# Rewrite of the output-projection and second-norm stage (`stage_join`): inline split, per-token-tile scheduling and work moved between engines

A Trainium2 kernel in raw Bass, reviewed for correctness before it was run.

## The reference

~~~python
import math
import jax, jax.numpy as jnp
from jax import lax
import numpy as np
D_MODEL = 1024
BATCH = 1
SEQ = 512
DEPTH = 1
MIX_WIDTH = D_MODEL
ATTN_WIDTH = D_MODEL // 2
HGRN_WIDTH = MIX_WIDTH - ATTN_WIDTH
DIFF_HEADS = 4
DIFF_VDIM = ATTN_WIDTH // DIFF_HEADS
DIFF_QK = DIFF_VDIM // 2
Q_BLOCK = 128
HGRN_HEADS = 4
HGRN_DIM = HGRN_WIDTH // HGRN_HEADS
HGRN_CHUNK = 64
PEER_HEADS = 8
N_KEYS = 128
N_EXPERTS = N_KEYS * N_KEYS
PEER_TOPK = 16
PEER_QDIM = 256
PEER_QHALF = PEER_QDIM // 2
PEER_TOKEN_BLOCK = 128
N_MOD = 6
EPS = 1e-6
SPLIT_SIZES = [DIFF_HEADS * 2 * DIFF_QK, DIFF_HEADS * 2 * DIFF_QK, ATTN_WIDTH,
               HGRN_WIDTH, HGRN_WIDTH, HGRN_WIDTH, HGRN_WIDTH]
IN_COLS = sum(SPLIT_SIZES)
SPLIT_POINTS = [int(v) for v in np.cumsum(SPLIT_SIZES)[:-1]]
kernel_name = "hybrid_diffattn_hgrn2_peer_block"
def rmsnorm(x, g):
    xf = x.astype(jnp.float32)
    y = xf * lax.rsqrt(jnp.mean(xf * xf, axis=-1, keepdims=True) + EPS)
    return (y * g.astype(jnp.float32)).astype(x.dtype)
def diff_attention(q, k, v, lam):
    B, H, _, S, d = q.shape
    nblk = S // Q_BLOCK
    scale = 1.0 / math.sqrt(d)
    qb = q.reshape(B, H, 2, nblk, Q_BLOCK, d).transpose(3, 0, 1, 2, 4, 5)
    kpos = jnp.arange(S)
    vf = v.astype(jnp.float32)
    def one_block(args):
        qi, i = args
        s = jnp.einsum('bhjqd,bhjkd->bhjqk', qi, k).astype(jnp.float32) * scale
        qpos = i * Q_BLOCK + jnp.arange(Q_BLOCK)
        mask = kpos[None, :] <= qpos[:, None]
        s = jnp.where(mask, s, -jnp.inf)
        p = jax.nn.softmax(s, axis=-1)
        a = p[:, :, 0] - lam * p[:, :, 1]
        return jnp.einsum('bhqk,bhkv->bhqv', a, vf)
    out = lax.map(one_block, (qb, jnp.arange(nblk)))
    return out.transpose(1, 2, 0, 3, 4).reshape(B, H, S, v.shape[-1])
def hgrn2_chunkwise(q, k, v, logf):
    B, H, S, dk = q.shape
    dv = v.shape[-1]
    C = HGRN_CHUNK
    n = S // C
    def to_chunks(t):
        return t.reshape(B, H, n, C, t.shape[-1]).transpose(2, 0, 1, 3, 4)
    qc, kc, vc, gc = to_chunks(q), to_chunks(k), to_chunks(v.astype(jnp.float32)), to_chunks(logf)
    bc = jnp.cumsum(gc, axis=-2)
    causal = jnp.tril(jnp.ones((C, C), dtype=bool))[..., None]
    def step(state, inp):
        q_, k_, v_, b_ = inp
        diff = b_[..., :, None, :] - b_[..., None, :, :]
        decay = jnp.exp(jnp.where(causal, diff, -jnp.inf))
        attn = jnp.einsum('bhtk,bhtsk,bhsk->bhts', q_, decay, k_)
        o_intra = jnp.einsum('bhts,bhsv->bhtv', attn, v_)
        o_inter = jnp.einsum('bhtk,bhkv->bhtv', q_ * jnp.exp(b_), state)
        b_last = b_[..., -1:, :]
        new_state = (jnp.exp(b_last[..., 0, :])[..., None] * state
                     + jnp.einsum('bhsk,bhsv->bhkv', k_ * jnp.exp(b_last - b_), v_))
        return new_state, o_intra + o_inter
    state0 = jnp.zeros((B, H, dk, dv), jnp.float32)
    _, ys = lax.scan(step, state0, (qc, kc, vc, bc))
    return ys.transpose(1, 2, 0, 3, 4).reshape(B, H, S, dv)
def hybrid_mixer(h, w_in, lam_qk, g_diff_sub, lb, g_hgrn_out, w_out, lam_init):
    B, S, _ = h.shape
    proj = h @ w_in
    aq, ak, av, hq, hf, hi, hg = jnp.split(proj, SPLIT_POINTS, axis=-1)
    aq = aq.reshape(B, S, DIFF_HEADS, 2, DIFF_QK).transpose(0, 2, 3, 1, 4)
    ak = ak.reshape(B, S, DIFF_HEADS, 2, DIFF_QK).transpose(0, 2, 3, 1, 4)
    av = av.reshape(B, S, DIFF_HEADS, DIFF_VDIM).transpose(0, 2, 1, 3)
    lq = lam_qk.astype(jnp.float32)
    lam = jnp.exp(jnp.sum(lq[0] * lq[1])) - jnp.exp(jnp.sum(lq[2] * lq[3])) + lam_init
    ao = diff_attention(aq, ak, av, lam)
    ao = rmsnorm(ao, g_diff_sub) * (1.0 - lam_init)
    ao = ao.transpose(0, 2, 1, 3).reshape(B, S, ATTN_WIDTH)
    def heads(t):
        return t.reshape(B, S, HGRN_HEADS, HGRN_DIM).transpose(0, 2, 1, 3)
    lbf = lb.astype(jnp.float32)
    f = lbf + (1.0 - lbf) * jax.nn.sigmoid(hf.astype(jnp.float32))
    logf = jnp.log(f)
    kk = 1.0 - f
    qh = jax.nn.silu(hq.astype(jnp.float32))
    ho = hgrn2_chunkwise(heads(qh), heads(kk), heads(hi), heads(logf))
    ho = rmsnorm(ho, g_hgrn_out).transpose(0, 2, 1, 3).reshape(B, S, HGRN_WIDTH)
    ho = ho * jax.nn.silu(hg.astype(jnp.float32))
    cat = jnp.concatenate([ao.astype(jnp.float32), ho], axis=-1).astype(h.dtype)
    return cat @ w_out
def peer(h, w_pq, sub_keys, expert_u, expert_v):
    B, S, D = h.shape
    q = (h @ w_pq).reshape(B, S, PEER_HEADS, 2, PEER_QHALF)
    s = jnp.einsum('bshjd,hjnd->bshjn', q, sub_keys).astype(jnp.float32)
    v1, i1 = lax.top_k(s[..., 0, :], PEER_TOPK)
    v2, i2 = lax.top_k(s[..., 1, :], PEER_TOPK)
    cand = (v1[..., :, None] + v2[..., None, :]).reshape(B, S, PEER_HEADS, PEER_TOPK * PEER_TOPK)
    cidx = (i1[..., :, None] * N_KEYS + i2[..., None, :]).reshape(B, S, PEER_HEADS, PEER_TOPK * PEER_TOPK)
    top_s, pos = lax.top_k(cand, PEER_TOPK)
    idx = jnp.take_along_axis(cidx, pos, axis=-1)
    gate = jax.nn.softmax(top_s, axis=-1)
    T = B * S
    nb = T // PEER_TOKEN_BLOCK
    hb_all = h.reshape(nb, PEER_TOKEN_BLOCK, D)
    ib_all = idx.reshape(nb, PEER_TOKEN_BLOCK, PEER_HEADS * PEER_TOPK)
    gb_all = gate.reshape(nb, PEER_TOKEN_BLOCK, PEER_HEADS * PEER_TOPK)
    def one_block(args):
        hb, ib, gb = args
        u = jnp.take(expert_u, ib, axis=0)
        a = jnp.einsum('tkd,td->tk', u, hb).astype(jnp.float32)
        w = gb * jax.nn.gelu(a, approximate=False)
        vsel = jnp.take(expert_v, ib, axis=0)
        return jnp.einsum('tk,tkd->td', w.astype(vsel.dtype), vsel)
    out = lax.map(one_block, (hb_all, ib_all, gb_all))
    return out.reshape(B, S, D)
def setup_inputs(seed: int = 0) -> dict:
    key = jax.random.key(seed)
    ks = jax.random.split(key, 20)
    f32 = jnp.float32
    D = D_MODEL
    nrm = lambda k, shp, s: jax.random.normal(k, shp, f32) * s
    gain = lambda k, shp: 1.0 + 0.02 * jax.random.normal(k, shp, f32)
    return {
        "x": nrm(ks[0], (BATCH, SEQ, D), 1.0),
        "c": nrm(ks[1], (BATCH, D), 1.0),
        "w_ada": nrm(ks[2], (DEPTH, D, N_MOD * D), 0.5 * D ** -0.5),
        "b_ada": nrm(ks[3], (DEPTH, N_MOD * D), 0.02),
        "g_pre_mix": gain(ks[4], (DEPTH, D)),
        "g_post_mix": gain(ks[5], (DEPTH, D)),
        "g_pre_ffn": gain(ks[6], (DEPTH, D)),
        "g_post_ffn": gain(ks[7], (DEPTH, D)),
        "w_in": nrm(ks[8], (DEPTH, D, IN_COLS), D ** -0.5),
        "lam_qk": nrm(ks[9], (DEPTH, 4, DIFF_QK), 0.1),
        "g_diff_sub": gain(ks[10], (DEPTH, DIFF_VDIM)),
        "lb_theta": nrm(ks[11], (DEPTH + 1, HGRN_WIDTH), 0.1),
        "g_hgrn_out": gain(ks[12], (DEPTH, HGRN_DIM)),
        "w_out": nrm(ks[13], (DEPTH, MIX_WIDTH, D), MIX_WIDTH ** -0.5),
        "w_pq": nrm(ks[14], (DEPTH, D, PEER_HEADS * PEER_QDIM), D ** -0.5),
        "sub_keys": nrm(ks[15], (DEPTH, PEER_HEADS, 2, N_KEYS, PEER_QHALF), PEER_QHALF ** -0.5),
        "expert_u": nrm(ks[16], (DEPTH, N_EXPERTS, D), D ** -0.5),
        "expert_v": nrm(ks[17], (DEPTH, N_EXPERTS, D), D ** -0.5),
    }
def reference(x, c, w_ada, b_ada, g_pre_mix, g_post_mix, g_pre_ffn, g_post_ffn, w_in, lam_qk,
              g_diff_sub, lb_theta, g_hgrn_out, w_out, w_pq, sub_keys, expert_u, expert_v):
    lb_all = jnp.cumsum(jax.nn.softmax(lb_theta.astype(jnp.float32), axis=0), axis=0)
    c_act = jax.nn.silu(c)
    for l in range(DEPTH):
        lam_init = 0.8 - 0.6 * math.exp(-0.3 * l)
        mod = (c_act @ w_ada[l] + b_ada[l])[:, None, :]
        sh1, sc1, gt1, sh2, sc2, gt2 = jnp.split(mod, N_MOD, axis=-1)
        h = rmsnorm(x, g_pre_mix[l]) * (1.0 + sc1) + sh1
        y = hybrid_mixer(h, w_in[l], lam_qk[l], g_diff_sub[l], lb_all[l], g_hgrn_out[l], w_out[l], lam_init)
        x = x + gt1 * rmsnorm(y, g_post_mix[l])
        h = rmsnorm(x, g_pre_ffn[l]) * (1.0 + sc2) + sh2
        y = peer(h, w_pq[l], sub_keys[l], expert_u[l], expert_v[l])
        x = x + gt2 * rmsnorm(y, g_post_ffn[l])
    return x
_drawn_inputs = setup_inputs
def setup_inputs(seed=0):
    import zlib
    import numpy as np
    out = dict(_drawn_inputs(seed))
    spreads = {}
    factors = {'g_post_ffn': 8.0, 'lam_qk': 3.484, 'lb_theta': 4.566, 'g_hgrn_out': 3.08}
    for name, (base, spread) in spreads.items():
        noise = np.random.default_rng([zlib.crc32(name.encode()), seed]).standard_normal(out[name].shape)
        drawn = base * np.exp(spread * noise) if base else spread * noise
        out[name] = __import__('jax').numpy.asarray(drawn.astype(out[name].dtype))
    for name, factor in factors.items():
        out[name] = (out[name] * factor).astype(out[name].dtype)
    return out
~~~

## The kernel before

This version passed the check below.

Parts that the change does not touch are left out, as marked.

~~~python
from contextlib import ExitStack
import concourse.bass as bass
from concourse import mybir
F32 = mybir.dt.float32
F32R = mybir.dt.float32r
BF16 = mybir.dt.bfloat16
U32 = mybir.dt.uint32
ALU = mybir.AluOpType
ACT = mybir.ActivationFunctionType
AX_X = mybir.AxisListType.X
P = 128
D = 1024
S = 512
TT = S // P
KC = D // P
HEADS = 4
HD = 128
QK = 64
W4 = HEADS * S
PH = 8
TOPK = 16
NKEY = 128
HJ = 2 * PH
LAM_INIT = 0.2
EPS = 1e-6
NEG = -1e30
LOWEST = -3.0e38
RAW = 4
SPLIT = (2, 4)
UNIT = 1024
JG = 4
GROUPS = NKEY // JG
TB = 32
DT = TT - 1
LONE = TT - DT
SD = DT * P
SO = LONE * P
NTB = SD // TB
SLOTS = PH * TOPK
FETCH = DT + RAW - 1
CHUNK_K = 16
KEPT = 28
ORDER = [(t, half) for t in range(DT, TT) for half in range(2)] + [(t, half) for half in range(2) for t in range(DT)]
# ... lines 44 to 63 left out
def build(nc, a):
    with ExitStack() as outer:
        m = Memory()
        def sb(name, shape, dt=F32, stack=outer):
            return stack.enter_context(nc.sbuf_tensor(name, shape, dt))
        def sem(name):
            return outer.enter_context(nc.semaphore(name))
        m.sb, m.sem = sb, sem
        m.psum = [outer.enter_context(nc.psum_tensor(f"bank{i}", [P, 512], F32)) for i in range(8)]
# ... lines 73 to 154 left out
PASSES = ((0, 0), (0, 1), (1, 0))
# ... lines 156 to 218 left out
ADA = 2
ADA_SLOTS = 4
ADA_PE = (0, 1, 6, 7)
PAIR = 2 * ADA
PAIRS_FIRST = (2, 4)
PAIRS_LATER = tuple(range(8, 24, 2))
PAIR_HALF = (0, 1, 0, 1, 0, 1, 0, 0)
PAIR_UNIT = (2, 4, 7, 10, 13, 16, 18, 22)
PAIR_BEFORE = (None, None, 0, 1, 2, 3, 4, 6)
# ... lines 228 to 295 left out
def stage_project(nc, a, m):
# ... lines 297 to 309 left out
    with ExitStack() as own:
# ... lines 311 to 381 left out
        def _(pool):
# ... lines 383 to 387 left out
            nc.gpsimd.memset(m.ones[:], 1.0).then_inc(const_ready, 1)
            nc.gpsimd.memset(m.eps[:], EPS).then_inc(const_ready, 1)
            nc.gpsimd.memset(m.zero[:], 0.0).then_inc(const_ready, 1)
            m.pool.then(pool, nc.gpsimd.memset(restart[:], 1.0))
            nc.gpsimd.memset(restart[:].rearrange("p (n c) -> p n c", c=CHUNK)[:, :, 0:1], 0.0
                             ).then_inc(restart_ready, 1)
        @block.scalar
        def _(act):
            act.wait_ge(const_ready, 3)
            act.wait_ge(small, 48)
            nc.scalar.activation(m.cact[:], m.cact[:], ACT.Silu).then_inc(c_ready, 1)
            norm_stats(nc, act, m, x, scratch[:], lambda e, t: e.wait_ge(x_landed[t], 16), stats)
            for dc in range(KC):
                act.wait_ge(transposed, dc + 1)
                nc.scalar.activation(xT[:, dc, :], m.psum[dc % 2][:], ACT.Copy).then_inc(bank_free, 1)
            for u in range(2):
                act.wait_ge(m.unit_landed[u], 16)
                nc.scalar.activation(hl[:, 0, u, :], raw[:, u, :], ACT.Copy).then_inc(m.unit_hi, 1)
            act.wait_ge(bank_free, KC)
            act.wait_ge(scale_ready, 1)
            for dc in range(KC):
                if dc % 2 == 0:
                    modulate(nc, m, xT[:, dc, :], xT[:, dc, :], True, 0, dc).then_inc(even_ready, 1)
                    act.wait_ge(even_ready, dc // 2 + 1)
                else:
                    act.wait_ge(odd_ready, dc // 2 + 1)
                nc.scalar.activation(m.actT[:, 0, dc, :], xT[:, dc, :], ACT.Copy).then_inc(hi_ready, 1)
            units_hi(nc, act, m, raw, hl, 0, 16, 2)
            units_hi(nc, act, m, raw, hl, 16, RAW)
            act.wait_ge(theta_diff, 1)
            nc.scalar.activation(m.lb[:, 0, :], theta[:, 0:HEADS], ACT.Sigmoid).then_inc(sig_ready, 1)
            act.wait_ge(m.unit_evac, 16)
            nc.scalar.activation(f, f, ACT.Sigmoid).then_inc(sig_ready, 1)
            nc.scalar.activation(q, q, ACT.Silu).then_inc(sig_ready, 1)
# ... lines 422 to 425 left out
            hg = m.projN[:, TT * S:2 * TT * S]
            act.wait_ge(m.unit_evac, 16 + 2 * TT)
            nc.scalar.activation(hg, hg, ACT.Silu)
        @block.vector
        def _(dve):
# ... lines 431 to 439 left out
            nc.vector.scalar_tensor_tensor(m.scale[:], m.mod[:, 8:16], 1.0, m.gains[:, 0, :],
                                           ALU.add, ALU.mult).then_inc(scale_ready, 1)
            dve.wait_ge(bank_free, KC)
            def modulate_odd(dc):
                nc.vector.tensor_scalar(xT[:, dc, :], xT[:, dc, :], m.scale[:, dc:dc + 1], m.mod[:, dc:dc + 1],
                                        ALU.mult, ALU.add).then_inc(odd_ready, 1)
            dve.wait_ge(scale_ready, 1)
            modulate_odd(1)
            modulate_odd(3)
            for dc in range(KC):
                dve.wait_ge(hi_ready, dc + 1)
                nc.vector.tensor_tensor(m.actT[:, 1, dc, :], xT[:, dc, :], m.actT[:, 0, dc, :].bitcast(F32),
                                        ALU.subtract).then_inc(piece_lo, 1)
                if dc < 2:
                    modulate_odd(2 * dc + 5)
# ... lines 455 to 464 left out
            nc.vector.tensor_tensor(theta[:, 0:HEADS], theta[:, 0:HEADS], theta[:, HEADS:2 * HEADS],
                                    ALU.subtract).then_inc(theta_diff, 1)
            def gates_of_recurrence(g):
                V = nc.vector
                if g == 0:
# ... lines 470 to 475 left out
                    dve.wait_ge(m.ada_dved, len(PAIRS_FIRST) + PAIR_HALF.index(1, 5) + 1)
                    V.tensor_scalar(m.kk, f, -1.0, 1.0, ALU.mult, ALU.add).then_inc(gate_ready, 1)
                elif g == 1:
                    dve.wait_ge(log_ready, 1)
# ... lines 480 to 484 left out
        def _(pe):
# ... lines 486 to 498 left out
            last.then_inc(first_summed, 1)
            pe.wait_ge(bank_free, KC)
            column_units_pe(nc, pe, m, hl, 0, 0, 16, piece_lo)
            row_units_pe(nc, pe, m, hl, 16, 16, 3)
    m.units, m.evacs = 28, 28
LEVELS = ("own", 8, 16, 32, 64)
OWN = 8
OWN_REF = 3
CHUNK = P
NCH = S // CHUNK
STEPS_A = HEADS * TT
LEVEL_AT = 8
LEVEL_END = LEVEL_AT + HEADS * len(LEVELS) // 2
ITEMS = {1: 0, 3: 1, 5: 2, 7: 3, 9: 4, 11: "kb"}
SLOT_E = (0, 0, 1, 0, 1)
SLOT_F = ((0, 1), (2, 2), (3, 3), (0, 0), (1, 1))
def stage_mix(nc, a, m):
    with ExitStack() as own:
# ... lines 517 to 526 left out
        E = m.wada[:, 0:2].rearrange("p s a k n -> p s (a k n)")
        F = sb("F", [P, 4, W4])
# ... lines 529 to 540 left out
        Z = sb("Z", [P, 2, 2])
# ... lines 542 to 637 left out
        def _(act):
            A = nc.scalar.activation
            act.wait_ge(lam_sums, 1)
            A(lams[:, 2:4], lams[:, 0:2], ACT.Exp).then_inc(lam_exps, 1)
            for n in range(STEPS_A + 2):
                if n < STEPS_A:
# ... lines 644 to 647 left out
                    for j in range(2):
                        A(prob[:, j, 0:k], m.psum[2 * (n % 2) + j][:, 0:k], ACT.Exp, bias=nbias[:, n % 2, j:j + 1],
                          scale=QK ** -0.5, accum_out=Z[:, n % 2, j:j + 1]).then_inc(probs_ready, 1)
                if n >= 2:
                    h, t = divmod(n - 2, TT)
                    act.wait_ge(attn_out, n - 1)
                    A(cat[:, t, h * HD:(h + 1) * HD], m.psum[5][:, 0:HD], ACT.Copy).then_inc(attn_read, 1)
                if 1 <= n <= STEPS_A:
                    k = ((n - 1) % TT + 1) * P
                    act.wait_ge(mixed_tr, n)
                    if n >= 3:
                        act.wait_ge(attn_out, n - 2)
                    A(mixedT[:, (n - 1) % 2, 0:k], m.psum[4][:, 0:k], ACT.Copy).then_inc(mixedT_ready, 1)
                if n >= 2:
                    act.wait_ge(attn_read, n - 1)
# ... lines 663 to 665 left out
                if item == 0:
                    act.wait_ge(diff_ready, 1)
                    m.act.then(act, A(E[:, 1, :], E[:, 0, :], ACT.Exp))
                    A(E[:, 0, :], E[:, 0, :], ACT.Exp, scale=-1.0).then_inc(exp_ready, 1)
                elif item == "kb":
                    act.wait_ge(diff_ready, len(LEVELS) + 1)
# ... lines 672 to 674 left out
                elif item is not None:
# ... lines 676 to 679 left out
                    A(e[:, :, h:], e[:, :, h:], ACT.Exp).then_inc(exp_ready, 1)
            A(ss[:, 0], ss[:, 0], ACT.Sqrt, bias=m.eps[:, 0:1], scale=1.0 / HD).then_inc(roots, 1)
            for n in range(NCH - 1):
                act.wait_ge(kb_tr, n + 1)
                A(kbT[:, n, :], m.psum[n % 2][:], ACT.Copy).then_inc(kbT_ready, 1)
            act.wait_ge(f_ready, 2 * len(LEVELS) + 2)
            for t in range(TT):
                act.wait_ge(hgrn_read, t + 1)
                A(E[:, 0, t * S:(t + 1) * S], cat[:, t, S:], ACT.Square).then_inc(squares, 1)
            act.wait_ge(sums, TT)
            A(ss[:, 1], ss[:, 1], ACT.Sqrt, bias=m.eps[:, 0:1], scale=1.0 / HD).then_inc(roots, 1)
        @block.vector
        def _(dve):
            V = nc.vector
# ... lines 694 to 710 left out
            for n in range(STEPS_A + 2):
# ... lines 712 to 719 left out
                if 1 <= n <= STEPS_A:
# ... lines 721 to 729 left out
                    V.scalar_tensor_tensor(mixed[:, o % 2, 0:k], prob[:, 1, 0:k], rz[:, o % 2, 1:2],
                                           mixed[:, o % 2, 0:k], ALU.mult, ALU.add).then_inc(mixed_ready, 1)
                item = ITEMS.get(n)
                if item is not None:
                    if item == 0:
                        bv = b.rearrange("p (n c) -> p n c", c=OWN)
                        e = E[:, 0, :].rearrange("p (n c) -> p n c", c=OWN)
                        ref = bv[:, :, OWN_REF:OWN_REF + 1].to_broadcast([P, W4 // OWN, OWN])
                        V.tensor_tensor(e, bv, ref, ALU.subtract).then_inc(diff_ready, 1)
                    elif item == "kb":
                        dve.wait_ge(f_ready, 2 * len(LEVELS))
# ... lines 741 to 743 left out
                    else:
                        dve.wait_ge(f_ready, 2 if item <= 2 else 2 * (item - 1))
                        h = LEVELS[item]
                        bv = b.rearrange("p (n c) -> p n c", c=2 * h)
                        e = E[:, SLOT_E[item], :].rearrange("p (n c) -> p n c", c=2 * h)
                        ref = bv[:, :, h - 1:h].to_broadcast([P, W4 // (2 * h), 2 * h])
                        V.tensor_tensor(e, bv, ref, ALU.subtract).then_inc(diff_ready, 1)
                if n == LEVEL_AT - 1:
                    dve.wait_ge(mod_summed, LEVEL_AT)
# ... lines 753 to 758 left out
            def inverse_norms(half):
                dve.wait_ge(roots, half + 1)
                V.reciprocal(ss[:, half], ss[:, half]).then_inc(inverses, 1)
                dve.wait_ge(inverses, half + 1)
            inverse_norms(0)
            for n in range(NCH - 1):
# ... lines 765 to 769 left out
                else:
# ... lines 771 to 773 left out
                    m.dve.then(dve, V.tensor_tensor(st, before, dec, ALU.mult))
                    V.tensor_tensor(st, st, kv, ALU.add).then_inc(state_ready, 1)
            def sum_squares(t):
                dve.wait_ge(squares, t + 1)
                V.tensor_reduce(ss[:, 1, t, :], E[:, 0, t * S:(t + 1) * S].rearrange("p (h v) -> p h v", v=HD),
                                AX_X, ALU.add).then_inc(sums, 1)
            for t in range(TT):
                dve.wait_ge(hgrn_out, t + 1)
# ... lines 782 to 790 left out
        def _(pe):
            T = nc.tensor
# ... lines 793 to 833 left out
                    if n == LEVEL_AT:
                        pe.wait_ge(mod_read, 1)
                    level_matmuls(n)
                if 1 <= n <= STEPS_A:
                    o = n - 1
                    pe.wait_ge(mixed_ready, o + 1)
                    if o >= 1:
                        pe.wait_ge(mixedT_ready, o)
                    for kb in range(o % TT + 1):
                        last = T.transpose(m.psum[4][:, kb * P:(kb + 1) * P], mixed[:, o % 2, kb * P:(kb + 1) * P],
                                           m.ident[:])
                    last.then_inc(mixed_tr, 1)
            pe.wait_ge(f_ready, 2 * len(LEVELS) + 2)
            for n in range(NCH - 1):
                if n >= 2:
                    pe.wait_ge(kbT_ready, n - 1)
                for h in range(HEADS):
                    last = T.transpose(m.psum[n % 2][:, h * HD:(h + 1) * HD],
                                       F[:, 3, h * S + n * CHUNK:h * S + (n + 1) * CHUNK], m.ident[:])
                last.then_inc(kb_tr, 1)
            for n in range(NCH - 1):
                pe.wait_ge(kbT_ready, n + 1)
                if n >= 2:
                    pe.wait_ge(state_ready, n - 1)
                for h in range(HEADS):
                    last = T.matmul(m.psum[2 + n % 2][:, h * HD:(h + 1) * HD], kbT[:, n, h * HD:(h + 1) * HD],
                                    hi[:, n, h * HD:(h + 1) * HD], start=True, stop=True)
                last.then_inc(kv_done, 1)
            pe.wait_ge(attn_read, STEPS_A)
            pe.wait_ge(level_copied, HEADS * len(LEVELS))
            for t in range(NCH):
                if t >= 1:
                    pe.wait_ge(state_ready, t)
                for h in range(HEADS):
                    at = slice(h * S + t * CHUNK, h * S + (t + 1) * CHUNK)
                    out = m.psum[4 + t][:, h * HD:(h + 1) * HD]
                    last = T.matmul(out, attnT[:, h, t * CHUNK:(t + 1) * CHUNK], hi[:, t, h * HD:(h + 1) * HD],
                                    start=True, stop=(t == 0))
                    if t >= 1:
                        last = T.matmul(out, F[:, 2, at], state[:, t - 1, h * HD:(h + 1) * HD], start=False, stop=True)
                last.then_inc(hgrn_out, 1)
    m.keep.close()
def stage_join(nc, a, m):
    h2T = m.actT
    with ExitStack() as own:
        m.actT = m.sb("catT", [P, 2, KC, S], F32R, own)
        catT = m.actT
        raw, hl = m.raw, m.hl
        x = m.sb("x3", [P, TT, D], F32, own)
        piece = m.sb("piece3", [P, 2, S], F32, own)
        scratch = m.sb("scratch3", [P, D], F32, own)
        gcol = m.sb("gcol", [P, 2, KC], F32, own)
        diag = m.sb("diag", [P, 2 * KC, P], F32, own)
        y = m.rows[:].rearrange("p t d -> p (t d)").rearrange("p (g t n) -> p t g n", g=2, t=TT)
        sem = m.sem
        x_landed = sem("x_again_landed")
        diag_ready, row_ready = sem("diag_ready"), sem("row_ready")
        cat_tr, cat_free, cat_lo, cat_hi = sem("cat_tr"), sem("cat_free"), sem("cat_lo"), sem("cat_hi")
        stats = sem("stats3")
        x2_ready, x2_stored = sem("x2_ready"), sem("x2_stored")
        stats_b, xn_ready = sem("stats3b"), sem("xn_ready3")
        transposed, bank_free, hi_ready, piece_lo = sem("tr3"), sem("free3"), sem("hi3"), sem("lo3")
        squared, parts_added = sem("squared3"), sem("parts_added")
        parts = m.sb("sumsq_parts", [P, 2, TT], F32, own)
        n0, e0 = m.units, m.evacs
        block = own.enter_context(nc.Block())
        @block.sync
        def _(sp):
            def residual(k):
                if isinstance(k, int) and k == 0:
                    sp.dma_start(x[:], a.x.rearrange("(t p) d -> p t d", p=P)).then_inc(x_landed, 16)
            units_load(nc, sp, m, a.w_out, raw, n0, 8, residual)
            for u in range(RAW):
                sp.wait_ge(m.unit_lo, n0 + 8 - RAW + 1 + u)
                sp.dma_start(raw[:, u, :], a.w_pq[u]).then_inc(m.unit_landed[u], 16)
            sp.wait_ge(x2_ready, TT)
            sp.dma_start(a.x2, x[:]).then_inc(x2_stored, 16)
            sp.wait_ge(x2_stored, 16)
        @block.gpsimd
        def _(pool):
            for u in range(RAW):
                pool.wait_ge(m.unit_hi, n0 + 8 + u + 1)
                nc.gpsimd.tensor_tensor(hl[:, 1, u, :], raw[:, u, :], hl[:, 0, u, :].bitcast(F32), ALU.subtract
                                        ).then_inc(m.unit_lo, 1)
        @block.scalar
        def _(act):
            A = nc.scalar.activation
            def hi(n, landed):
                u = n % RAW
                act.wait_ge(m.unit_landed[u], landed)
                A(hl[:, 0, u, :], raw[:, u, :], ACT.Copy).then_inc(m.unit_hi, 1)
            rounds = n0 // RAW
            def first_hi():
                for n in range(2):
                    hi(n, (rounds + 1) * 16)
            split_act(nc, act, m, catT, 4, piece, cat_tr, cat_free, cat_lo, cat_hi, False, 0, first_hi)
            def squares(g):
                act.wait_ge(m.unit_used, n0 + (g + 1) * RAW)
                for t in range(TT):
                    A(scratch[:, (t % 2) * S:(t % 2 + 1) * S], m.psum[4 + t][:], ACT.Square,
                      accum_out=parts[:, g, t:t + 1]).then_inc(squared, 1)
                    act.wait_ge(squared, g * TT + t + 1)
            for n in range(2, 8):
                if n == 7:
                    squares(0)
                if n >= RAW:
                    act.wait_ge(m.unit_used, n0 + n - RAW + 1)
                hi(n, (rounds + n // RAW + 1) * 16)
            squares(1)
            act.wait_ge(parts_added, 1)
            A(m.rstd[:], m.ss[:], ACT.Sqrt, bias=m.eps[:, 0:1], scale=1.0 / D).then_inc(stats, 1)
            norm_stats(nc, act, m, x, scratch[:], lambda e, t: e.wait_ge(x2_ready, t + 1), stats_b)
            for n in range(8, 8 + RAW):
                act.wait_ge(m.unit_used, n0 + n - RAW + 1)
                hi(n, (rounds + n // RAW + 1) * 16)
            split_act(nc, act, m, h2T, 4, piece, transposed, bank_free, piece_lo, hi_ready, True, 24)
        @block.vector
        def _(dve):
            V = nc.vector
            for w, (gate, gain) in enumerate(((16, 1), (40, 3))):
                m.dve.then(dve, V.tensor_tensor(gcol[:, w, :], m.mod[:, gate:gate + KC], m.gains[:, gain, :],
                                                ALU.mult))
            for c in range(2 * KC):
                V.tensor_scalar(diag[:, c, :], m.ident[:], gcol[:, c // KC, c % KC:c % KC + 1], None, ALU.mult
                                ).then_inc(diag_ready, 1)
            def first_lo():
                for u in range(2):
                    unit_lo(nc, dve, m, raw, hl, u, n0 + u)
            split_dve(nc, dve, catT, piece, cat_hi, cat_lo, first_lo)
            for c in range(4):
                dve.wait_ge(row_ready, c + 1)
                m.dve.then(dve, V.tensor_copy(m.rowg[:, c // 2, (c % 2) * S:(c % 2 + 1) * S], m.psum[c][:]))
            m.dve.then(dve, V.scalar_tensor_tensor(m.scale[:], m.mod[:, 32:40], 1.0, m.gains[:, 2, :],
                                                   ALU.add, ALU.mult))
            def times_gain(g, t, bank):
                dve.wait_ge(squared, g * TT + t + 1)
                return V.tensor_tensor(y[:, t, g], bank, m.rowg[:, 0, g * S:(g + 1) * S], ALU.mult)
            row_units_dve(nc, dve, m, raw, hl, None, n0, e0, 2, None, 2, times_gain)
            V.tensor_tensor(m.ss[:], parts[:, 0], parts[:, 1], ALU.add).then_inc(parts_added, 1)
            dve.wait_ge(stats, 1)
            dve.wait_ge(x_landed, 16)
            m.dve.then(dve, V.reciprocal(m.rstd[:], m.rstd[:]))
            dve.wait_ge(m.unit_evac, e0 + 2 * TT)
            for t in range(TT):
                xt = x[:, t, :].rearrange("p (g n) -> p g n", g=2)
                V.scalar_tensor_tensor(xt, y[:, t], m.rstd[:, t:t + 1], xt, ALU.mult, ALU.add).then_inc(x2_ready, 1)
            norm_rows_dve(nc, dve, m, x, m.rows, stats_b, 1, xn_ready)
            split_dve(nc, dve, h2T, piece, hi_ready, piece_lo)
        @block.tensor
        def _(pe):
            def gain_row(c):
                pe.wait_ge(diag_ready, 4 * c + 4)
                nc.tensor.matmul(m.psum[c][:], m.ones[:], diag[:, 4 * c:4 * c + 4, :].rearrange("p c n -> p (c n)"),
                                 start=True, stop=True).then_inc(row_ready, 1)
            transpose_pe(nc, pe, m, m.rows, 4, None, cat_free, cat_tr, gain_row)
            pe.wait_ge(cat_free, KC)
            row_units_pe(nc, pe, m, hl, n0, e0, 2, cat_lo)
            pe.wait_ge(m.unit_evac, e0 + 2 * TT)
            transpose_pe(nc, pe, m, m.rows, 4, xn_ready, bank_free, transposed)
    m.units += 8
    m.evacs += 8
    m.actT = h2T
ROWS = [(a, 1 + a, TOPK // (a + 1)) for a in range(5)] + [(5, 8, 2), (8, 16, 1)]
NCAND = sum((a1 - a0) * n for a0, a1, n in ROWS)
PRE = GROUPS
EARLY = 5 * JG
ROUNDS = (HJ + EARLY) // RAW
assert ROUNDS == PH + 1
def candidate_sums(eng, out, first, second):
    at = 0
    for a0, a1, n in ROWS:
        c = a1 - a0
        o = out[:, :, at:at + c * n].rearrange("p h (a b) -> p h a b", a=c)
        last = eng.tensor_tensor(o, first[:, :, a0:a1].unsqueeze(3).to_broadcast([P, TT, c, n]),
                                 second[:, :, 0:n].unsqueeze(2).to_broadcast([P, TT, c, n]), ALU.add)
        at += c * n
    return last
def stage_select(nc, a, m):
    with ExitStack() as own:
        def sb(name, shape, dt=F32):
            return m.sb(name, shape, dt, own)
        qT = sb("qT", [P, RAW, S])
        keys = sb("keys", [P, HJ * NKEY])
        raw, hl = m.raw, m.hl
        scores = sb("key_scores", [P, HJ, TT * NKEY])
        early = qT[:, 0:2, :]
        rest = sb("rest", [P, 2 * TT, NKEY])
        v = sb("v", [P, 2 * TT, TOPK])
        vi = sb("vi", [P, 2, 2 * TT, TOPK], U32)
        vf = sb("vf", [P, 2, 2, TT, TOPK])
        cand = sb("cand", [P, TT, NCAND])
        cand2 = sb("cand2", [P, TT, NCAND])
        code = sb("code", [P, 2, TT, NCAND])
        top = sb("top", [P, TT, PH, TOPK])
        pos = sb("pos", [P, TT, TOPK], U32)
        hit = sb("hit", [P, 2, TT * TOPK, NCAND])
        room = m.room
        n = 3 * DT * SLOTS
        slots = room[:, 0:n].rearrange("p (t w n) -> p t w n", t=DT, w=3)
        slots_u = room[:, n:n + 3 * TT * SLOTS].bitcast(U32).rearrange("p (w t n) -> p w t n", t=TT, w=3)
        chosen = room[:, TT * D - TT * SLOTS:].rearrange("p (t h k) -> p t h k", t=TT, h=PH)
        n = m.iota_end
        places = room[:, n:n + NCAND]
        token = room[:, n + NCAND:n + NCAND + LONE]
        n += NCAND + LONE
        total = room[:, n:n + TT * PH].rearrange("p (t h) -> p t h", t=TT)
        sem = m.sem
# ... lines 1041 to 1052 left out
        def _(sp):
            sp.dma_start(keys[:], a.keys).then_inc(keys_landed, 16)
            units_load(nc, sp, m, a.w_pq, raw, n0, HJ, done=RAW)
            def body(i, first):
                for u in range(RAW):
                    sp.wait_ge(m.unit_lo, i + (n0 + HJ - RAW + 1 + u))
                    sp.dma_start(raw[:, u, :], a.u[bass.ds(i + u, 1), :, :].rearrange("a p f -> p (a f)")
                                 ).then_inc(m.unit_landed[u], 16)
                    if not (first and u < 2):
                        sp.wait_ge(m.unit_evac, i + (e0 + HJ + u - 1))
                        sp.dma_start(a.early[bass.ds(i + (u - 2), 1), :, :].rearrange("a p f -> p (a f)"),
                                     early[:, u % 2, :]).then_inc(early_stored[u % 2], 16)
# ... lines 1065 to 1067 left out
            for u in range(2):
                sp.wait_ge(m.unit_evac, e0 + HJ + early_units - 1 + u)
                sp.dma_start(a.early[early_units - 2 + u], early[:, u, :]).then_inc(early_stored[u], 16)
            for u in range(RAW):
                sp.wait_ge(m.unit_lo, n0 + HJ + early_units - RAW + 1 + u)
                sp.dma_start(raw[:, u, :], a.u[early_units + u]).then_inc(m.unit_landed[u], 16)
            for u in range(2):
                sp.wait_ge(early_stored[u], 16 * early_units // 2)
        @block.gpsimd
        def _(pool):
            g = nc.gpsimd
            for out, pattern, step in ((places, [[1, NCAND]], 0), (m.iota, [[1, NKEY]], 0),
                                       (m.iota_bf, [[1, NKEY], [0, ROUND]], 0), (token, [[P, LONE]], 1)):
                g.iota(out, pattern, base=SD if step else 0, channel_multiplier=step,
                       allow_small_or_imprecise_dtypes=True).then_inc(iota_ready, 1)
            def codes(k, b):
                pool.wait_ge(index_ready, k)
# ... lines 1085 to 1094 left out
            def low(k, u):
                pool.wait_ge(m.unit_hi, k * RAW + (n0 + u + 1))
                g.tensor_tensor(hl[:, 1, u % m.split, :], raw[:, u, :], hl[:, 0, u % m.split, :].bitcast(F32),
                                ALU.subtract).then_inc(m.unit_lo, 1)
            def round_(k, b, at):
                for u in range(RAW):
# ... lines 1101 to 1110 left out
        def _(act):
            def hi(i, k, u):
                act.wait_ge(m.unit_landed[u], k * 16 + (n0 // RAW + 1) * 16)
                act.wait_ge(m.unit_used, i + (n0 - m.split + 1 + u))
                nc.scalar.activation(hl[:, 0, u % m.split, :], raw[:, u, :], ACT.Copy).then_inc(m.unit_hi, 1)
            def read_queries(i, u):
                act.wait_ge(m.unit_used, i + (n0 + u + 1))
                nc.scalar.activation(qT[:, u % RAW, :], m.psum[u % 2][:], ACT.Copy).then_inc(m.unit_evac, 1)
            def read_scores(i, u):
                act.wait_ge(scored, i + (u + 1))
                nc.scalar.activation(scores[:, bass.ds(i + u, 1), :].rearrange("p a n -> p (a n)"),
                                     m.psum[2 + u % RAW][:], ACT.Copy).then_inc(scores_read, 1)
            def queries_round(i, k, first):
                for u in range(RAW):
# ... lines 1125 to 1133 left out
            def early_round(i, k, first):
                for u in range(RAW):
# ... lines 1136 to 1138 left out
                    elif not first or u >= 1:
                        act.wait_ge(m.unit_used, i + (n0 + HJ + u))
                        if not (first and u < 3):
                            act.wait_ge(early_stored[(u - 1) % 2], k * 32 + 16 * ((u - 1) // 2))
                        nc.scalar.activation(early[:, (u - 1) % 2, :], m.psum[(u - 1) % 2][:], ACT.Gelu
                                             ).then_inc(m.unit_evac, 1)
                    if first and u < 2:
                        read_scores(HJ, u - 2)
# ... lines 1147 to 1151 left out
            early_round(EARLY - RAW, EARLY // RAW - 1, False)
            act.wait_ge(m.unit_used, n0 + HJ + early_units)
            act.wait_ge(early_stored[1], 16 * (early_units // 2 - 1))
            nc.scalar.activation(early[:, 1, :], m.psum[1][:], ACT.Gelu).then_inc(m.unit_evac, 1)
            for t in range(DT):
                act.wait_ge(slots_tr, t + 1)
# ... lines 1158 to 1162 left out
        def _(dve):
            V = nc.vector
# ... lines 1165 to 1205 left out
            V.tensor_tensor(tops, tops, total.rearrange("p t h -> p (t h)").unsqueeze(2)
                            .to_broadcast([P, TT * PH, TOPK]), ALU.subtract).then_inc(shifted, 1)
            dve.wait_ge(exps, 1)
            st.then(dve, V.tensor_reduce(total.rearrange("p t h -> p (t h)"), tops, AX_X, ALU.add))
# ... lines 1210 to 1227 left out
        def _(pe):
            def unit(i, u, first):
                pe.wait_ge(m.unit_lo, i + (n0 + 1 + u))
                if not (first and u < 2):
                    pe.wait_ge(m.unit_evac, i + (e0 - 1 + u))
                for kc in range(KC):
                    for j, (x, z) in enumerate(PASSES):
                        last = nc.tensor.matmul(m.psum[u % 2][:], hl[:, x, u % m.split, kc * P:(kc + 1) * P],
                                                m.actT[:, z, kc, :], start=(kc == 0 and j == 0),
                                                stop=(kc == KC - 1 and j == 2))
                last.then_inc(m.unit_used, 1)
            def score(i, u, first):
                if first:
                    pe.wait_ge(keys_landed, 16)
                pe.wait_ge(m.unit_evac, i + (e0 + 1 + u))
                if not first:
                    pe.wait_ge(scores_read, i + (u + 1 - RAW))
# ... lines 1245 to 1271 left out
ROUND = 8
ACT_ROWS = 4
PER = 4
CHUNKS = ROUND // PER
GATE_PAIRS = SD // (2 * TB)
BUFS = 2
DROW = NKEY * SD + 1024
def stage_gates(nc, a, m):
    with ExitStack() as own:
# ... lines 1281 to 1306 left out
        def _(sp):
            def store_acts(n):
                sp.wait_ge(m.unit_evac, e0 + n + 1)
                sp.dma_start(a.early[EARLY + n], acts[:, n % RAW, :]).then_inc(acts_stored[n % RAW], 16)
            def store_gates(q):
# ... lines 1312 to 1317 left out
            for n in range(RAW, count + RAW):
                sp.wait_ge(m.unit_lo, n0 + n - RAW + 1)
                sp.dma_start(raw[:, n % RAW, :], a.u[EARLY + n]).then_inc(m.unit_landed[n % RAW], 16)
                store_acts(n - RAW)
                if n % per_half == 2 and n > RAW + 2:
# ... lines 1323 to 1342 left out
        def _(act):
            A = nc.scalar.activation
            def hi(n):
                act.wait_ge(m.unit_landed[n % RAW], (n0 // RAW + n // RAW + 1) * 16)
                act.wait_ge(m.unit_used, n0 - m.split + 1 + n)
                A(hl[:, 0, n % m.split, :], raw[:, n % RAW, :], ACT.Copy).then_inc(m.unit_hi, 1)
            def gelu(n):
                act.wait_ge(m.unit_used, n0 + n + 1)
                if n >= RAW:
                    act.wait_ge(acts_stored[n % RAW], 16 * (n // RAW))
                A(acts[:, n % RAW, :], m.psum[n % 2][:], ACT.Gelu).then_inc(m.unit_evac, 1)
            def scale_rows(r):
                act.wait_ge(hits_ready, r + 1)
# ... lines 1356 to 1382 left out
        def _(dve):
            V = nc.vector
            m.dve.then(dve, V.tensor_copy(first_bf[:], slotsT[:, 0, :]))
            def low(n):
                dve.wait_ge(m.unit_hi, n0 + n + 1)
                V.tensor_tensor(hl[:, 1, n % m.split, :], raw[:, n % RAW, :], hl[:, 0, n % m.split, :].bitcast(F32),
                                ALU.subtract).then_inc(m.unit_lo, 1)
            def onehots(r):
                if r >= BUFS:
# ... lines 1392 to 1417 left out
        def _(pe):
            def tile(i, n, first):
                pe.wait_ge(m.unit_lo, i * per_half + (n0 + 1 + n))
                if not (first and n < 2):
                    pe.wait_ge(m.unit_evac, i * per_half + (e0 - 1 + n))
                for kc in range(KC):
                    for j, (x, z) in enumerate(PASSES):
                        last = nc.tensor.matmul(m.psum[n % 2][:], hl[:, x, n % m.split, kc * P:(kc + 1) * P],
                                                m.actT[:, z, kc, :], start=(kc == 0 and j == 0),
                                                stop=(kc == KC - 1 and j == 2))
                last.then_inc(m.unit_used, 1)
            def round_(i, b, first):
                pe.wait_ge(pool_rows, i * per_half + (b + 1))
# ... lines 1431 to 1451 left out
WEIGHED_FROM = EARLY + SD // ROUND
def stage_rest(nc, a, m):
    with ExitStack() as own:
# ... lines 1455 to 1464 left out
        def _(sp):
# ... lines 1466 to 1481 left out
            for n in range(RAW, count + RAW):
                if n < count:
                    sp.wait_ge(m.unit_lo, n0 + n - RAW + 1)
                    sp.dma_start(raw[:, n % RAW, :], a.u[WEIGHED_FROM + n]).then_inc(m.unit_landed[n % RAW], 16)
                store(n - RAW)
                if n % JG == 3 and 2 <= n // JG < count // JG:
# ... lines 1488 to 1491 left out
        def _(act):
            A = nc.scalar.activation
# ... lines 1494 to 1514 left out
        def _(dve):
            V = nc.vector
# ... lines 1517 to 1559 left out
SEQUENCE = group_order()
TILES = [g * JG + j for g, _ in SEQUENCE for j in range(JG)]
def stage_experts(nc, a, m):
    with ExitStack() as own:
# ... lines 1564 to 1673 left out
        def _(act):
            A = nc.scalar.activation
# ... lines 1676 to 1704 left out
        def _(dve):
            V = nc.vector
# ... lines 1707 to 1790 left out
def kernel(**inputs):
# ... lines 1792 to 1807 left out
    arrays = {
# ... lines 1809 to 1816 left out
        "small": np.concatenate([np.tile(get("lam_qk")[0].reshape(1, -1), (P, 1)), by_partition(theta[0]),
                                 by_partition(theta[1]), np.tile(get("g_diff_sub"), (P, 1)),
                                 np.tile(get("g_hgrn_out"), (P, 1))], axis=1),
# ... lines 1820 to 1827 left out
    for name, value in arrays.items():
        arrays[name] = value = np.ascontiguousarray(value)
        a.__dict__[name] = nc.dram_tensor(f"in_{name}", value.shape, F32, kind="ExternalInput").ap()
    a.x2 = nc.dram_tensor("x2", (P, TT, D), F32).ap()
    a.early = nc.dram_tensor("early_activations", (PRE * JG, P, S), F32).ap()
    a.gates = nc.dram_tensor("expert_gates", (P, DROW), F32).ap()
    a.out = nc.dram_tensor("out", (S, D), F32, kind="ExternalOutput").ap()
# ... lines 1835 to 1838 left out
~~~

## The change

The stage that projects the mixer output, adds the gated residual and prepares the feed-forward input is rescheduled so that its engines overlap more. The concatenated rows are split into high and low parts straight from PSUM. The second half of the projection runs token tile by token tile, so that square sums, residual, second norm and transposes pipeline behind it. The gain diagonals move to GpSimd, the low parts of the prefetched query units move to the vector engine, and the final modulation is divided between the scalar and vector engines.

~~~diff
--- before.py
+++ after.py
@@ -875,27 +875,31 @@
     m.keep.close()
 def stage_join(nc, a, m):
     h2T = m.actT
     with ExitStack() as own:
-        m.actT = m.sb("catT", [P, 2, KC, S], F32R, own)
-        catT = m.actT
+        catT = m.sb("catT", [P, 2, KC, S], F32R, own)
         raw, hl = m.raw, m.hl
         x = m.sb("x3", [P, TT, D], F32, own)
-        piece = m.sb("piece3", [P, 2, S], F32, own)
+        piece = m.sb("piece3", [P, 4, S], F32, own)
         scratch = m.sb("scratch3", [P, D], F32, own)
         gcol = m.sb("gcol", [P, 2, KC], F32, own)
         diag = m.sb("diag", [P, 2 * KC, P], F32, own)
-        y = m.rows[:].rearrange("p t d -> p (t d)").rearrange("p (g t n) -> p t g n", g=2, t=TT)
+        y = m.rows
+        xn = m.rows
         sem = m.sem
         x_landed = sem("x_again_landed")
         diag_ready, row_ready = sem("diag_ready"), sem("row_ready")
-        cat_tr, cat_free, cat_lo, cat_hi = sem("cat_tr"), sem("cat_free"), sem("cat_lo"), sem("cat_hi")
+        cat_tr, cat_lo, cat_hi = sem("cat_tr"), sem("cat_lo"), sem("cat_hi")
+        tile_done, part_ready = sem("tile_done3"), sem("part_ready3")
         stats = sem("stats3")
         x2_ready, x2_stored = sem("x2_ready"), sem("x2_stored")
         stats_b, xn_ready = sem("stats3b"), sem("xn_ready3")
-        transposed, bank_free, hi_ready, piece_lo = sem("tr3"), sem("free3"), sem("hi3"), sem("lo3")
-        squared, parts_added = sem("squared3"), sem("parts_added")
+        transposed, hi_ready, piece_lo = sem("tr3"), sem("hi3"), sem("lo3")
+        even_ready, odd_ready = sem("even_modulated3"), sem("odd_modulated3")
+        squared = sem("squared3")
         parts = m.sb("sumsq_parts", [P, 2, TT], F32, own)
+        first_part = m.sb("first_part", [P, TT], F32, own)
+        root = m.sb("root", [P, TT], F32, own)
         n0, e0 = m.units, m.evacs
         block = own.enter_context(nc.Block())
         @block.sync
         def _(sp):
@@ -910,90 +914,182 @@
             sp.dma_start(a.x2, x[:]).then_inc(x2_stored, 16)
             sp.wait_ge(x2_stored, 16)
         @block.gpsimd
         def _(pool):
-            for u in range(RAW):
-                pool.wait_ge(m.unit_hi, n0 + 8 + u + 1)
-                nc.gpsimd.tensor_tensor(hl[:, 1, u, :], raw[:, u, :], hl[:, 0, u, :].bitcast(F32), ALU.subtract
-                                        ).then_inc(m.unit_lo, 1)
+            g = nc.gpsimd
+            for w, (gate, gain) in enumerate(((16, 1), (40, 3))):
+                m.pool.then(pool, g.tensor_tensor(gcol[:, w, :], m.mod[:, gate:gate + KC], m.gains[:, gain, :],
+                                                  ALU.mult))
+            for c in range(2 * KC):
+                g.tensor_scalar(diag[:, c, :], m.ident[:], gcol[:, c // KC, c % KC:c % KC + 1], None, ALU.mult
+                                ).then_inc(diag_ready, 1)
         @block.scalar
         def _(act):
             A = nc.scalar.activation
-            def hi(n, landed):
-                u = n % RAW
-                act.wait_ge(m.unit_landed[u], landed)
-                A(hl[:, 0, u, :], raw[:, u, :], ACT.Copy).then_inc(m.unit_hi, 1)
             rounds = n0 // RAW
-            def first_hi():
-                for n in range(2):
-                    hi(n, (rounds + 1) * 16)
-            split_act(nc, act, m, catT, 4, piece, cat_tr, cat_free, cat_lo, cat_hi, False, 0, first_hi)
-            def squares(g):
-                act.wait_ge(m.unit_used, n0 + (g + 1) * RAW)
-                for t in range(TT):
-                    A(scratch[:, (t % 2) * S:(t % 2 + 1) * S], m.psum[4 + t][:], ACT.Square,
-                      accum_out=parts[:, g, t:t + 1]).then_inc(squared, 1)
-                    act.wait_ge(squared, g * TT + t + 1)
-            for n in range(2, 8):
-                if n == 7:
-                    squares(0)
+            def hi(n):
+                act.wait_ge(m.unit_landed[n % RAW], (rounds + n // RAW + 1) * 16)
                 if n >= RAW:
                     act.wait_ge(m.unit_used, n0 + n - RAW + 1)
-                hi(n, (rounds + n // RAW + 1) * 16)
-            squares(1)
-            act.wait_ge(parts_added, 1)
-            A(m.rstd[:], m.ss[:], ACT.Sqrt, bias=m.eps[:, 0:1], scale=1.0 / D).then_inc(stats, 1)
-            norm_stats(nc, act, m, x, scratch[:], lambda e, t: e.wait_ge(x2_ready, t + 1), stats_b)
-            for n in range(8, 8 + RAW):
-                act.wait_ge(m.unit_used, n0 + n - RAW + 1)
-                hi(n, (rounds + n // RAW + 1) * 16)
-            split_act(nc, act, m, h2T, 4, piece, transposed, bank_free, piece_lo, hi_ready, True, 24)
+                A(hl[:, 0, n % RAW, :], raw[:, n % RAW, :], ACT.Copy).then_inc(m.unit_hi, 1)
+            def square_of_y(g, t):
+                if t < TT - 1:
+                    act.wait_ge(tile_done, g * (TT - 1) + t + 1)
+                else:
+                    act.wait_ge(m.unit_used, n0 + (g + 1) * RAW)
+                A(scratch[:, (t % 2) * S:(t % 2 + 1) * S], m.psum[4 + t][:], ACT.Square,
+                  accum_out=parts[:, g, t:t + 1]).then_inc(squared, 1)
+                act.wait_ge(squared, g * TT + t + 1)
+            for dc in range(KC):
+                act.wait_ge(cat_tr, dc + 1)
+                A(catT[:, 0, dc, :], m.psum[dc % 4][:], ACT.Copy).then_inc(cat_hi, 1)
+                if dc in (1, 3):
+                    hi(dc // 2)
+            for n in range(2, 7):
+                hi(n)
+            for t in range(TT - 1):
+                square_of_y(0, t)
+            hi(7)
+            square_of_y(0, TT - 1)
+            for t in range(TT):
+                if t == TT - 1:
+                    for n in range(8, 11):
+                        hi(n)
+                square_of_y(1, t)
+                if t == 0:
+                    act.wait_ge(part_ready, 1)
+                A(m.rstd[:, t:t + 1], parts[:, 1, t:t + 1], ACT.Sqrt, bias=first_part[:, t:t + 1], scale=1.0 / D
+                  ).then_inc(stats, 1)
+                act.wait_ge(x2_ready, t + 1)
+                m.act.then(act, A(scratch[:], x[:, t, :], ACT.Square, accum_out=m.ss[:, t:t + 1]))
+                A(root[:, t:t + 1], m.ss[:, t:t + 1], ACT.Sqrt, bias=m.eps[:, 0:1], scale=1.0 / D).then_inc(stats_b, 1)
+            for dc in range(KC):
+                if dc % 2 == 0:
+                    act.wait_ge(transposed, dc + 1)
+                    if dc >= 4:
+                        act.wait_ge(piece_lo, dc - 3)
+                    modulate(nc, m, piece[:, dc % 4, :], m.psum[dc][:], True, 24, dc).then_inc(even_ready, 1)
+                    act.wait_ge(even_ready, dc // 2 + 1)
+                else:
+                    act.wait_ge(odd_ready, dc // 2 + 1)
+                A(h2T[:, 0, dc, :], piece[:, dc % 4, :], ACT.Copy).then_inc(hi_ready, 1)
+                if dc == 1:
+                    hi(11)
         @block.vector
         def _(dve):
             V = nc.vector
-            for w, (gate, gain) in enumerate(((16, 1), (40, 3))):
-                m.dve.then(dve, V.tensor_tensor(gcol[:, w, :], m.mod[:, gate:gate + KC], m.gains[:, gain, :],
-                                                ALU.mult))
-            for c in range(2 * KC):
-                V.tensor_scalar(diag[:, c, :], m.ident[:], gcol[:, c // KC, c % KC:c % KC + 1], None, ALU.mult
-                                ).then_inc(diag_ready, 1)
-            def first_lo():
-                for u in range(2):
-                    unit_lo(nc, dve, m, raw, hl, u, n0 + u)
-            split_dve(nc, dve, catT, piece, cat_hi, cat_lo, first_lo)
+            def lo(n):
+                unit_lo(nc, dve, m, raw, hl, n % RAW, n0 + n)
+            def times_gain(g, t):
+                dve.wait_ge(squared, g * TT + t + 1)
+                V.tensor_tensor(y[:, t, g * S:(g + 1) * S], m.psum[4 + t][:], m.rowg[:, 0, g * S:(g + 1) * S], ALU.mult
+                                ).then_inc(m.unit_evac, 1)
+            for dc in range(KC):
+                dve.wait_ge(cat_hi, dc + 1)
+                V.tensor_tensor(catT[:, 1, dc, :], m.psum[dc % 4][:], catT[:, 0, dc, :].bitcast(F32), ALU.subtract
+                                ).then_inc(cat_lo, 1)
+                if dc in (1, 3):
+                    lo(dc // 2)
+            for n in range(2, 4):
+                lo(n)
             for c in range(4):
                 dve.wait_ge(row_ready, c + 1)
                 m.dve.then(dve, V.tensor_copy(m.rowg[:, c // 2, (c % 2) * S:(c % 2 + 1) * S], m.psum[c][:]))
             m.dve.then(dve, V.scalar_tensor_tensor(m.scale[:], m.mod[:, 32:40], 1.0, m.gains[:, 2, :],
                                                    ALU.add, ALU.mult))
-            def times_gain(g, t, bank):
-                dve.wait_ge(squared, g * TT + t + 1)
-                return V.tensor_tensor(y[:, t, g], bank, m.rowg[:, 0, g * S:(g + 1) * S], ALU.mult)
-            row_units_dve(nc, dve, m, raw, hl, None, n0, e0, 2, None, 2, times_gain)
-            V.tensor_tensor(m.ss[:], parts[:, 0], parts[:, 1], ALU.add).then_inc(parts_added, 1)
-            dve.wait_ge(stats, 1)
+            for n in range(4, 7):
+                lo(n)
+            for t in range(TT - 1):
+                times_gain(0, t)
+            lo(7)
+            times_gain(0, TT - 1)
+            V.tensor_scalar(first_part[:], parts[:, 0, :], 1.0 / D, EPS, ALU.mult, ALU.add).then_inc(part_ready, 1)
             dve.wait_ge(x_landed, 16)
-            m.dve.then(dve, V.reciprocal(m.rstd[:], m.rstd[:]))
-            dve.wait_ge(m.unit_evac, e0 + 2 * TT)
             for t in range(TT):
-                xt = x[:, t, :].rearrange("p (g n) -> p g n", g=2)
-                V.scalar_tensor_tensor(xt, y[:, t], m.rstd[:, t:t + 1], xt, ALU.mult, ALU.add).then_inc(x2_ready, 1)
-            norm_rows_dve(nc, dve, m, x, m.rows, stats_b, 1, xn_ready)
-            split_dve(nc, dve, h2T, piece, hi_ready, piece_lo)
+                if t == TT - 1:
+                    for n in range(8, 10):
+                        lo(n)
+                times_gain(1, t)
+                dve.wait_ge(stats, t + 1)
+                m.dve.then(dve, V.reciprocal(m.rstd[:, t:t + 1], m.rstd[:, t:t + 1]))
+                dve.wait_ge(m.unit_evac, e0 + TT + t + 1)
+                V.scalar_tensor_tensor(x[:, t, :], y[:, t, :], m.rstd[:, t:t + 1], x[:, t, :], ALU.mult, ALU.add
+                                       ).then_inc(x2_ready, 1)
+                dve.wait_ge(stats_b, t + 1)
+                m.dve.then(dve, V.reciprocal(root[:, t:t + 1], root[:, t:t + 1]))
+                V.tensor_scalar(xn[:, t, :], x[:, t, :], root[:, t:t + 1], None, ALU.mult).then_inc(xn_ready, 1)
+            def modulate_odd(dc):
+                dve.wait_ge(transposed, dc + 1)
+                if dc >= 4:
+                    dve.wait_ge(piece_lo, dc - 3)
+                V.tensor_scalar(piece[:, dc % 4, :], m.psum[dc][:], m.scale[:, dc:dc + 1], m.mod[:, 24 + dc:25 + dc],
+                                ALU.mult, ALU.add).then_inc(odd_ready, 1)
+            modulate_odd(1)
+            modulate_odd(3)
+            for dc in range(KC):
+                dve.wait_ge(hi_ready, dc + 1)
+                V.tensor_tensor(h2T[:, 1, dc, :], piece[:, dc % 4, :], h2T[:, 0, dc, :].bitcast(F32), ALU.subtract
+                                ).then_inc(piece_lo, 1)
+                if dc in (1, 3):
+                    modulate_odd(dc + 4)
+            for n in range(10, 12):
+                lo(n)
         @block.tensor
         def _(pe):
-            def gain_row(c):
-                pe.wait_ge(diag_ready, 4 * c + 4)
-                nc.tensor.matmul(m.psum[c][:], m.ones[:], diag[:, 4 * c:4 * c + 4, :].rearrange("p c n -> p (c n)"),
+            T = nc.tensor
+            def matmuls(t, u):
+                for c in range(2):
+                    kc = 2 * u + c
+                    for j, (p, q) in enumerate(PASSES):
+                        last = T.matmul(m.psum[4 + t][:], catT[:, p, kc, t * P:(t + 1) * P],
+                                        hl[:, q, u, c * S:(c + 1) * S], start=(kc == 0 and j == 0),
+                                        stop=(kc == KC - 1 and j == 2))
+                return last
+            for dc in range(KC):
+                if dc >= 4:
+                    pe.wait_ge(cat_lo, dc - 3)
+                for t in range(TT):
+                    last = T.transpose(m.psum[dc % 4][:, t * P:(t + 1) * P], m.rows[:, t, dc * P:(dc + 1) * P],
+                                       m.ident[:])
+                last.then_inc(cat_tr, 1)
+            for u in range(RAW):
+                pe.wait_ge(m.unit_lo, n0 + u + 1)
+                pe.wait_ge(cat_lo, 2 * u + 2)
+                for t in range(TT):
+                    last = matmuls(t, u)
+                    if u == RAW - 1 and t < TT - 1:
+                        last.then_inc(tile_done, 1)
+                last.then_inc(m.unit_used, 1)
+                if u == 0:
+                    for c in range(4):
+                        pe.wait_ge(cat_lo, 5 + c)
+                        pe.wait_ge(diag_ready, 4 * c + 4)
+                        T.matmul(m.psum[c][:], m.ones[:], diag[:, 4 * c:4 * c + 4, :].rearrange("p c n -> p (c n)"),
                                  start=True, stop=True).then_inc(row_ready, 1)
-            transpose_pe(nc, pe, m, m.rows, 4, None, cat_free, cat_tr, gain_row)
-            pe.wait_ge(cat_free, KC)
-            row_units_pe(nc, pe, m, hl, n0, e0, 2, cat_lo)
-            pe.wait_ge(m.unit_evac, e0 + 2 * TT)
-            transpose_pe(nc, pe, m, m.rows, 4, xn_ready, bank_free, transposed)
+            for t in range(TT):
+                pe.wait_ge(m.unit_evac, e0 + t + 1)
+                for u in range(RAW):
+                    if t == 0:
+                        pe.wait_ge(m.unit_lo, n0 + RAW + u + 1)
+                    last = matmuls(t, u)
+                    if t == TT - 1:
+                        last.then_inc(m.unit_used, 1)
+                if t < TT - 1:
+                    last.then_inc(tile_done, 1)
+            def turn(dc, t):
+                return T.transpose(m.psum[dc][:, t * P:(t + 1) * P], xn[:, t, dc * P:(dc + 1) * P], m.ident[:])
+            for dc in range(KC):
+                if dc == 4:
+                    pe.wait_ge(m.unit_evac, e0 + 2 * TT)
+                for t in range(TT - 1):
+                    if dc == 0:
+                        pe.wait_ge(xn_ready, t + 1)
+                    turn(dc, t)
+            pe.wait_ge(xn_ready, TT)
+            for dc in range(KC):
+                turn(dc, TT - 1).then_inc(transposed, 1)
     m.units += 8
     m.evacs += 8
-    m.actT = h2T
 ROWS = [(a, 1 + a, TOPK // (a + 1)) for a in range(5)] + [(5, 8, 2), (8, 16, 1)]
 NCAND = sum((a1 - a0) * n for a0, a1, n in ROWS)
 PRE = GROUPS
 EARLY = 5 * JG
~~~

## The check

The check is the build for the chip, then a run in the instruction-level simulator with its race detector on. The run must end, and the outputs must be finite and agree with the reference within bounds. The ways it can end:

A. it passes
B. a data race: two accesses to the same memory (SBUF, PSUM or DRAM) that nothing orders, a PSUM bank conflict among them
C. a semaphore race: a wait that different increments can meet, or an increment or clear that is not ordered with a wait and can change what the wait sees
D. deadlock or hang: instructions wait on each other for ever, whether the build finds the cycle, the simulator stops, or the run times out
E. NaN or inf turns up in an output or on the way
F. wrong values: finite, but they differ from the reference by more than the check allows
G. a read of memory that was never written or still holds another tile's data, or an access out of bounds
H. the build refuses the kernel: no space, an operand or instruction that the hardware rules do not allow, or a check of the builder such as low-precision accumulation
I. the chip stops the program with an error

## The review, before the run

`n0 = e0 = 28`, so `rounds` is 7. Helper bodies are not shown; their behaviour is inferred from earlier calls.

**Unit counters.** ACT issues `hi` for 0, 1, 2–6, 7, 8–10, 11. DVE issues `lo` for 0, 1, 2–3, 4–6, 7, 8–9, 10–11. Each issues twelve, in order. PE adds four to `unit_used` in the first half, then one per `u` at `t == TT - 1`, eight in all. `times_gain` adds eight to `unit_evac`. The closing `+= 8` values still hold. Each semaphore that engines increment here has one incrementing engine.

**Weight slots.** `hi(4)` waits for `unit_used` 29, the last matmul of unit 0. `hi(8)` waits for 33, which is `t=3, u=0` of the second half; PE finishes in order, so the earlier tiles have finished with slot 0. SP refills `raw[u]` with `w_pq` after `unit_lo` 33+u, which is `lo(4+u)`.

**Banks 0–3.** Transpose `dc >= 4` waits `cat_lo, dc - 3`; that `lo` waited on `cat_hi`, so both readers of the old bank are done. Gain row `c` waits `cat_lo, 5 + c`, the last reader of bank `c`. The row copies precede `lo(4)`, which PE awaits before the second half and hence before the final transposes.

**Banks 4–7.** `tile_done` reaches 3 in the first half and 6 in the second, matching `g * (TT - 1) + t + 1`. Tile 3 uses `unit_used` 32 and 36. DVE reads after `squared`, so ACT and DVE never share a bank. PE restarts bank 4+t after `unit_evac` 29+t. Final transposes into banks 4–7 wait for 36. Each bank has one accumulation group open, so the PSUM page's rule that a starting matmul clears a whole bank's written bits does no harm.

**`m.rows` as cat, y and xn.** All cat transposes precede `cat_hi` 8, which DVE awaits before writing y. The residual reads `y[:, t, :]` after `unit_evac` 33+t. `xn[:, t, :]` is written after `stats_b`, which follows `x2_ready`. PE awaits `xn_ready` for every tile.

**Statistics.** `first_part` is parts0/D + EPS, read after `part_ready`. The square root adds parts1/D, giving the same mean square. Same-engine reuse of `scratch`, `parts`, `m.ss`, `rstd` and `root` is covered by `squared`, `m.act.then`, `stats`, `stats_b` and `m.dve.then`. The vector page warns that a same-engine read after write needs such a wait.

**Four piece slots.** ACT at `dc = 4, 6` waits `piece_lo` 1 and 3. DVE for 5 and 7 waits 2 and 4, just after producing them. `odd_ready` runs 1, 2, 3, 4 for 1, 3, 5, 7, matching `dc // 2 + 1`. `transposed` is attached to tile 3 of each bank, after that bank's other three.

**Cycles.** In each second-half tile the chain runs ACT square, DVE gain, ACT root, DVE residual, ACT square of x, DVE xn, always forward. At `t = 3`, `hi(8..10)` need only PE's tile 3, which needs `unit_evac` 32 from the first half. `lo(7)` precedes `times_gain(0, 3)` and needs only `hi(7)`. `hi(11)` needs `unit_used` 36 and the last `w_pq` load. No cycle found.

**Operands and space.** The low split has one PSUM input and an F32R output. GpSimd touches only SBUF, and `m.pool.then` orders `gcol` before `diag`. The stage owns about 68 KB per partition, against roughly 87 KB in `stage_select`. `m.actT` is no longer rebound, and `matmuls` names `catT` directly.

**Numerics.** The row statistics are algebraically unchanged. Odd feature chunks are modulated on DVE, as the first stage already does.

**Least trust.** The second-half loop at `t == TT - 1`, where `hi`, `lo`, tile 3 and the norm chain interlock. Its numbers close. What remains is hidden: the operand order of `modulate`, GpSimd `tensor_scalar` with a pointer scalar, and uniqueness of names such as `root`.

A 0.86, B 0.04, C 0.01, D 0.03, E 0.01, F 0.02, G 0.01, H 0.02, I 0.00

Forecast: A

## The result

The version passed the check. It also gave the right result on a Trainium2 chip.

## Why

The change passed the simulator check and the chip run. No run with a part left out is shown, so every slip below is marked "not run" and argued from the code.

**Weight slots under a tile-major second half.** In the second half PE now walks token tiles outside and units inside, so each slot is read on four outer trips. The line `if t == TT - 1: last.then_inc(m.unit_used, 1)` releases a slot only on the last tile. ACT's `hi(8)` waits for `n0 + n - RAW + 1` = 28 + 8 - 4 + 1 = 33. The first half leaves `unit_used` at 32, so 33 comes from the last tile's `u = 0`. ACT reaches `hi(8)` after `square_of_y(1, 2)`, which waits for PE's first three tiles. Releasing on `t == 0` would leave nothing to keep `hi(8)` from overwriting slot 0 before the last tile had read it (not run).

**Split straight from PSUM.** ACT copies a bank into `catT[:, 0]`, and DVE then reads the same bank for the low part. `dve.wait_ge(cat_hi, dc + 1)` keeps the two reads apart. PE refills the bank after `pe.wait_ge(cat_lo, dc - 3)`, so the later reader has finished. Waiting on `cat_hi` there would let PE write under DVE's read (not run). The gain rows reuse banks 0 to 3 behind `pe.wait_ge(cat_lo, 5 + c)`, which names the low part that last read each bank.

**Banks 4 to 7.** ACT squares a bank after `tile_done` or `unit_used`, and DVE multiplies it after `squared`. PE restarts it after `pe.wait_ge(m.unit_evac, e0 + t + 1)`. `tile_done` counts three per half, which is why the wait uses `g * (TT - 1) + t + 1`. With `g * TT`, the second half would wait for 5, 6 and 7. PE posts only 6, so ACT would wait for ever (not run).

**Order between ACT, DVE and PE.** `square_of_y(0, TT - 1)` stands in ACT's code before any `hi(8)`. That order is needed. PE's last tile waits for `unit_evac` 32, which DVE's `times_gain(0, TT - 1)` posts after that square. If `hi(8)` stood before the square, ACT would wait for PE's last tile, PE for DVE and DVE for ACT (not run).

**Four piece slots.** DVE's `modulate_odd(5)` waits for `piece_lo` 2. It is called at `dc == 1`, just after the low part that posts 2. Called one trip earlier, DVE would wait for its own later instruction (not run). `modulate_odd(7)` follows the low part of `dc == 3` and waits for 4 in the same way.

**One buffer, three contents.** `m.rows` holds the concatenated rows, then `y`, then `xn`. DVE passes `cat_hi` 8 before it writes `y`, and `cat_hi` 8 follows every transpose of the old rows. `xn` of a tile is written after `stats_b` of that tile. That follows `x2_ready`, hence the residual that read `y`.

**Numerics.** `first_part` holds the first half's mean square share plus `EPS`. The second half's `Sqrt` adds `parts[:, 1]` scaled by `1.0 / D`. `EPS` enters once, so the root is unchanged except for rounding. Leaving the bias at `m.eps` would drop half of each row's sum (not run).

The bodies of `modulate`, `unit_lo`, `m.dve.then`, `m.act.then` and `m.pool.then` are left out. That they order and compute as their uses suggest rests on the passing runs, not on lines shown. The evidence does not show whether the new schedule is faster.

## On a chip

A simulator pass leaves open whether the chip's real timing meets an ordering gap: the Trainium skill's page "PSUM — Partial Sum Buffer" says that two engines on one bank and quadrant at once, reads included, raise an error and can return wrong data. Here the chip run also gave the right result, which agrees with the waits in the code but does not measure their margins.

## The review in hindsight

The forecast was right. The deciding step was counting each semaphore over both halves: "`tile_done` reaches 3 in the first half and 6 in the second", and "`hi(8)` waits for 33, which is `t=3, u=0` of the second half". These two lines closed two of the places where the new loop order could have broken the old slot and bank rules.

One step was thin. The review says that at `t = 3` "`hi(8..10)` need only PE's tile 3". Those calls also wait for `m.unit_landed`, which needs the `w_pq` loads. SP issues those after `unit_lo` 33 to 35, posted by `lo(4)` to `lo(6)`. These precede the second half's loop in DVE's code, so no cycle arises, and the conclusion stands. The review had given the refill rule under "Weight slots" but in the cycle check named the load for `hi(11)` alone.

## What to carry to other kernels

When a loop nest is turned so that a shared operand is read on several outer trips, check that its release is posted on the last of those trips and recompute each wait value from the new posting points. When a semaphore is posted on only some trips, count its postings per outer pass and compare the stride used in the wait. When one engine both frees and refills a small ring, check that the freeing instruction stands before the waiting one in that engine's own code.
